# A change to a kernel

A Trainium2 kernel in Tile for eight cores. Each change is traced through the code before it is run; then its result is given, and at the end why.

## The inputs

From the reference program:

~~~python
D_MODEL = 1024
BATCH = 1
SEQ = 1024
DEPTH = 1
CHUNK = 64
Q_BLOCK = 128
DA_HEADS = 8
DA_HEAD_DIM = D_MODEL // (2 * DA_HEADS)
DA_WIDTH = DA_HEADS * 2 * DA_HEAD_DIM
ML_HEADS = 8
ML_WIDTH = D_MODEL
ML_HEAD_DIM = ML_WIDTH // ML_HEADS
CONV_K = 4
N_BUCKETS = 32
MAX_DISTANCE = 128
NORM_EPS = 1e-6
SUBLN_EPS = 1e-5
HEAD_LN_EPS = 1e-5
NEG_INF = -1e30
IN_SIZES = (DA_WIDTH, DA_WIDTH, DA_WIDTH, DA_WIDTH,
            ML_WIDTH, ML_WIDTH, ML_WIDTH, ML_WIDTH, ML_WIDTH,
            ML_HEADS, ML_HEADS, D_MODEL, D_MODEL)
D_IN = 4 * DA_WIDTH + 5 * ML_WIDTH + 2 * ML_HEADS + 2 * D_MODEL
kernel_name = "hybrid_diffattn_mlstm_gated_block"
_drawn_inputs = setup_float32
def setup_float32(seed: int = 0) -> dict:
    key = jax.random.key(0)
    ks = jax.random.split(key, 18)
    b_if = jnp.stack([
        _normal(ks[8], (DEPTH, ML_HEADS), 0.1),
        jnp.linspace(3.0, 6.0, ML_HEADS, dtype=jnp.float32)[None, :] + _normal(ks[9], (DEPTH, ML_HEADS), 0.1),
    ], axis=1)
    return {
        "x": _normal(ks[0], (BATCH, SEQ, D_MODEL), 1.0),
        "norm_w": 1.0 + _normal(ks[1], (DEPTH, D_MODEL), 0.02),
        "w_in": _normal(ks[2], (DEPTH, D_MODEL, D_IN), D_MODEL ** -0.5),
        "lam": _normal(ks[3], (DEPTH, 4, DA_HEAD_DIM), 0.1),
        "subln_w": 1.0 + _normal(ks[4], (DEPTH, 2 * DA_HEAD_DIM), 0.02),
        "rel_bias": _normal(ks[5], (N_BUCKETS, DA_HEADS), 0.1),
        "conv_w": _normal(ks[6], (DEPTH, 2, CONV_K, ML_WIDTH), CONV_K ** -0.5),
        "conv_b": _normal(ks[7], (DEPTH, 2, ML_WIDTH), 0.02),
        "b_if": b_if,
        "mh_w": 1.0 + _normal(ks[10], (DEPTH, ML_WIDTH), 0.02),
        "b_gate": _normal(ks[11], (DEPTH, 2, D_MODEL), 0.02),
        "w_pa": _normal(ks[12], (DEPTH, DA_WIDTH, D_MODEL), DA_WIDTH ** -0.5),
        "w_pm": _normal(ks[13], (DEPTH, ML_WIDTH, D_MODEL), ML_WIDTH ** -0.5),
        "w_out": _normal(ks[14], (DEPTH, D_MODEL, D_MODEL), D_MODEL ** -0.5),
        "norm_final": 1.0 + _normal(ks[15], (D_MODEL,), 0.02),
    }
def setup_float32(seed=0):
    import zlib
    import numpy as np
    out = dict(_drawn_inputs(seed))
    spreads = {}
    factors = {'norm_w': 4.098,
     'lam': 8.0,
     'subln_w': 28.683,
     'rel_bias': 3.353,
     'conv_b': 64.0,
     'mh_w': 37.419,
     'b_gate': 8.0,
     'norm_final': 8.171}
    for name, (base, spread) in spreads.items():
        noise = np.random.default_rng([zlib.crc32(name.encode()), seed]).standard_normal(out[name].shape)
        drawn = base * np.exp(spread * noise) if base else spread * noise
        out[name] = jnp.asarray(drawn.astype(out[name].dtype))
    for name, factor in factors.items():
        out[name] = (out[name] * factor).astype(out[name].dtype)
    return out
def setup_inputs():
    return {k: jnp.asarray(v).astype(jnp.bfloat16) for k, v in setup_float32(0).items()}
~~~

## The kernel

This version passes the check below.

~~~python
import math
import ml_dtypes
import numpy as np
import concourse.bass as bass
from concourse import mybir
from concourse.kernels.custom_comms.mesh import tile_mesh_allgather_device, tile_mesh_alltoall_device
ALL = ("core_a", "core_b", "hbm")
GROUPS = [list(range(8))]
BF = mybir.dt.bfloat16
F16 = mybir.dt.float16
F32 = mybir.dt.float32
ALU = mybir.AluOpType
ACT = mybir.ActivationFunctionType
AX = mybir.AxisListType
BIG = 1e30
def input_shard_spec():
    return {
        "rel_bias": (None, ALL),
        "conv_w": (None, None, None, ALL),
        "conv_b": (None, None, ALL),
        "mh_w": (None, ALL),
        "b_gate": (None, None, ALL),
    }
def _bucket(rel):
    n = abs(rel)
    b = 16 if rel > 0 else 0
    if n < 8:
        return b + n
    large = 8
    for k, edge in enumerate((12, 16, 23, 32, 46, 64, 91)):
        if n >= edge:
            large = 9 + k
    return b + min(large, 15)
def _consts():
    bf = ml_dtypes.bfloat16
    eye = np.eye(128, dtype=np.float32)
    oh = np.zeros((128, 384), np.float32)
    for j in range(384):
        oh[_bucket(j - 255), j] = 1.0
    cb = np.concatenate([eye, eye[::-1]], axis=1).astype(bf)
    tri = np.triu(np.ones((128, 128), np.float32))
    cf = np.concatenate([eye, tri, (1.0 - tri) * BIG], axis=1).astype(np.float32)
    pair = eye + np.roll(eye, 64, axis=1)
    cf = np.concatenate([cf, pair], axis=1).astype(np.float32)
    sel = np.zeros((8, 16), np.float32)
    for h in range(8):
        sel[h, h] = 1.0
        sel[h, 8 + h] = 1.0
    return cb, cf, eye.astype(np.float16), sel, oh[0:32].astype(bf)
def kernel(tc, ins, outs):
    nc = tc.nc
    out = outs[0]
    cb_np, cf_np, e16_np, sel_np, oh_np = _consts()
    d_oh = nc.inline_tensor(oh_np, name="c_oh")
    d_cb = nc.inline_tensor(cb_np, name="c_bf")
    d_cf = nc.inline_tensor(cf_np, name="c_f32")
    d_e16 = nc.inline_tensor(e16_np, name="c_e16")
    d_sel = nc.inline_tensor(sel_np, name="c_sel")
    x, w_in = ins["x"], ins["w_in"]
    import contextlib
    es = contextlib.ExitStack()
    with es:
        cp = es.enter_context(tc.sbuf_pool(name="cp", bufs=1))
        wk = es.enter_context(tc.sbuf_pool(name="wk", bufs=2))
        sm = es.enter_context(tc.sbuf_pool(name="sm", bufs=3))
        dp = es.enter_context(tc.tile_pool(name="dp", bufs=1, space=bass.MemoryType.DRAM))
        pL = es.enter_context(tc.psum_pool(name="pL", bufs=2))
        pP = es.enter_context(tc.psum_pool(name="pP", bufs=2))
        pT = es.enter_context(tc.psum_pool(name="pT", bufs=2))
        es.enter_context(tc.manual_schedule(engines={mybir.EngineType.SP}))
        xr = x[0].rearrange("(b p) d -> p b d", p=128)
        wr = w_in[0].rearrange("(k p) c -> p k c", p=128)
        xb = [cp.tile([128, 4, 1024], BF, name="xb%d" % h) for h in range(2)]
        W = {}
        for n in ("daq", "dak", "mlq", "mlk", "daz", "mlo", "mlz"):
            W[n] = cp.tile([128, 8, 128], BF, name="w_" + n, tag="w_" + n)
        wv = cp.tile([128, 8, 272], BF, name="wv")
        cb = cp.tile([128, 256], BF, name="cb")
        oh_t = cp.tile([32, 384], BF, name="oh_t")
        e16 = cp.tile([128, 128], F16, name="e16")
        cf = cp.tile([128, 512], F32, name="cf")
        ident, J, oh = cb[:, 0:128], cb[:, 128:256], oh_t[:]
        id32, tri32, nmask, pair = cf[:, 0:128], cf[:, 128:256], cf[:, 256:384], cf[:, 384:512]
        nh = cp.tile([128, 8], F32, name="nh")
        nc.gpsimd.memset(nh[:], -0.5)
        warm = cp.tile([128, 1], F32, name="warm")
        nc.gpsimd.memset(warm[:], 1.0)
        nc.gpsimd.tensor_tensor(out=warm[:], in0=warm[:], in1=nh[:, 0:1], op=ALU.pow)
        nc.sync.dma_start(out=xb[0][:, 0:1, :], in_=xr[:, 0:1, :])
        rb = cp.tile([32, 1], BF, name="rb")
        nc.scalar.dma_start(out=rb[:], in_=ins["rel_bias"][:, :])
        nc.scalar.dma_start(out=oh_t[:], in_=d_oh[:, :])
        nc.scalar.dma_start(out=e16[:], in_=d_e16[:, :])
        nc.sync.dma_start(out=xb[0][:, 1:2, :], in_=xr[:, 1:2, :])
        sv = cp.tile([22, 128], BF, name="sv")
        nc.scalar.dma_start(out=sv[0:8, :], in_=ins["norm_w"][0].rearrange("(k p) -> k p", p=128))
        nc.sync.dma_start(out=xb[0][:, 2:4, :], in_=xr[:, 2:4, :])
        nc.scalar.dma_start(out=cb[:], in_=d_cb[:, :])
        pid = nc.sync.partition_id()
        def wload(dst, sec_off):
            nc.sync.dma_start(out=dst, in_=wr[:, :, bass.ds(sec_off + pid * 128, 128)])
        wload(W["daq"][:], 0)
        wload(W["dak"][:], 1024)
        tp = pP.tile([1, 384], F32, tag="proj")
        nc.tensor.matmul(tp[:], lhsT=rb[:], rhs=oh, start=True, stop=True)
        t0 = cp.tile([1, 1], F32, name="t0")
        nc.vector.tensor_copy(out=t0[:], in_=tp[:, 0:1])
        ts = cp.tile([1, 384], BF, name="ts")
        nc.vector.tensor_scalar(out=ts[:], in0=tp[:], scalar1=t0[:, 0:1], scalar2=None, op0=ALU.subtract)
        td = dp.tile([1, 384], BF, name="td")
        wload(wv[:, :, 0:128], 2048)
        nc.sync.dma_start(out=td[:], in_=ts[:])
        wload(wv[:, :, 128:256], 6144)
        nc.sync.dma_start(out=wv[:, :, 256:272], in_=wr[:, :, 9216:9232])
        nc.sync.dma_start(out=xb[1][:, 0:2, :], in_=xr[:, 4:6, :])
        nc.sync.dma_start(out=xb[1][:, 2:4, :], in_=xr[:, 6:8, :])
        trev = cp.tile([128, 256], BF, name="trev")
        tda = td[:]
        nc.sync.dma_start(out=trev[:], in_=bass.AP(tda.tensor, tda.offset, [[1, 128], [1, 256]]))
        nc.vector.memset(trev[64:128, 192:256], -BIG)
        wload(W["daz"][:], 3072)
        nc.sync.dma_start(out=sv[8:9, :], in_=ins["subln_w"][:, :])
        nc.sync.dma_start(out=sv[9:10, :], in_=ins["mh_w"][:, :])
        nc.sync.dma_start(out=sv[10:12, :], in_=ins["b_gate"][0])
        nc.sync.dma_start(out=sv[12:20, :], in_=ins["conv_w"][0].rearrange("a j c -> (a j) c"))
        nc.sync.dma_start(out=sv[20:22, :], in_=ins["conv_b"][0])
        cbr = cp.tile([1, 128], BF, name="cbr")
        nc.sync.dma_start(out=cbr[:], in_=ins["conv_b"][0, 1:2, :])
        ones1 = cp.tile([1, 512], BF, name="ones1")
        nc.gpsimd.memset(ones1[:], 1.0)
        lamt = cp.tile([128, 256], BF, name="lamt")
        nc.sync.dma_start(out=lamt[:], in_=ins["lam"][0].rearrange("a h -> (a h)").partition_broadcast(128))
        wload(W["mlq"][:], 4096)
        nc.sync.dma_start(out=cf[:], in_=d_cf[:, :])
        selt = cp.tile([128, 16], F32, name="selt")
        nc.sync.dma_start(out=selt[:], in_=d_sel[bass.ds(pid, 1), :].broadcast_to([128, 16]))
        bif = cp.tile([128, 16], BF, name="bif")
        nc.sync.dma_start(out=bif[:], in_=ins["b_if"][0].rearrange("a h -> (a h)").partition_broadcast(128))
        wload(W["mlk"][:], 5120)
        wload(W["mlo"][:], 7168)
        wload(W["mlz"][:], 8192)
        wpa = cp.tile([128, 8, 1024], BF, name="wpa")
        wpm = cp.tile([128, 8, 1024], BF, name="wpm")
        wo = cp.tile([128, 8, 1024], BF, name="wo")
        for t, src in ((wpa, "w_pa"), (wpm, "w_pm"), (wo, "w_out")):
            nc.sync.dma_start(out=t[:], in_=ins[src][0].rearrange("(k p) c -> p k c", p=128))
        xo = cp.tile([128, 2, 512], BF, name="xo")
        nfb = cp.tile([128, 512], BF, name="nfb")
        for c2 in range(2):
            ps_ = slice(64 * c2, 64 * c2 + 64)
            cs_ = slice(512 * c2, 512 * c2 + 512)
            nc.sync.dma_start(out=nfb[ps_, :], in_=ins["norm_final"][cs_].partition_broadcast(64))
            for h in range(2):
                nc.sync.dma_start(out=xo[ps_, h, :], in_=x[0, bass.ds(h * 512 + pid * 64, 64), cs_])
        svp = pT.tile([128, 22], BF, tag="tr")
        nc.tensor.transpose(svp[:, 0:8], sv[0:8, :], ident[0:8, 0:8])
        svt = cp.tile([128, 8], F32, name="svt")
        nc.vector.tensor_copy(out=svt[:], in_=svp[:, 0:8])
        nwb = svt[:].unsqueeze(2).broadcast_to([128, 8, 128])
        xT = cp.tile([128, 8, 1024], F16, name="xT")
        ss = cp.tile([128, 8], F32, name="ss")
        rs = cp.tile([128, 8], F32, name="rs")
        def x_sq(b):
            junk = wk.tile([128, 1024], BF, tag="aT")
            nc.scalar.activation(out=junk[:], in_=xb[b // 4][:, b % 4, :], func=ACT.Square, accum_out=ss[:, b:b + 1])
            nc.gpsimd.tensor_scalar(out=rs[:, b:b + 1], in0=ss[:, b:b + 1], scalar1=1.0 / 1024, scalar2=1e-6, op0=ALU.mult, op1=ALU.add)
            nc.gpsimd.tensor_tensor(out=rs[:, b:b + 1], in0=rs[:, b:b + 1], in1=nh[:, 0:1], op=ALU.pow)
        def x_tr(b):
            xin = xb[b // 4][:, b % 4, :]
            dg = wk.tile([128, 128], F16, tag="yn")
            nc.vector.tensor_scalar(out=dg[:], in0=e16[:], scalar1=rs[:, b:b + 1], scalar2=None, op0=ALU.mult)
            tr = pL.tile([128, 8, 128], F32, tag="L", name="xt%d" % b)
            for k in range(8):
                nc.tensor.matmul(tr[:, k, :], lhsT=xin[:, k * 128:(k + 1) * 128], rhs=dg[:], start=True, stop=True)
            return tr
        def x_out(b, tr, nd):
            nc.vector.tensor_tensor(out=xT[:, 0:nd, b * 128:(b + 1) * 128], in0=tr[:, 0:nd, :], in1=nwb[:, 0:nd, :], op=ALU.mult)
            for k in range(nd, 8):
                nc.scalar.activation(out=xT[:, k, b * 128:(b + 1) * 128], in_=tr[:, k, :], func=ACT.Copy, scale=svt[:, k:k + 1])
        ET = mybir.EngineType
        def x_half(hf, nd):
            with tc.manual_schedule(engines={ET.Pool, ET.DVE, ET.Activation, ET.PE}):
                bl = list(range(4 * hf, 4 * hf + 4))
                for b in bl:
                    x_sq(b)
                trs = {bl[0]: x_tr(bl[0]), bl[1]: x_tr(bl[1])}
                for b in bl:
                    x_out(b, trs[b], nd)
                    if b + 2 in bl:
                        trs[b + 2] = x_tr(b + 2)
        x_half(0, 8)
        def projT(wt, half):
            ps = pP.tile([128, 512], F32, tag="proj")
            for k in range(8):
                nc.tensor.matmul(ps[:], lhsT=wt[:, k, :], rhs=xT[:, k, half * 512:(half + 1) * 512], start=(k == 0), stop=(k == 7))
            return ps
        HS = [slice(0, 512), slice(512, 1024)]
        qT = cp.tile([128, 1024], F16, name="qT")
        kT = cp.tile([128, 1024], F16, name="kT")
        vda = cp.tile([128, 8, 128], BF, name="vda")
        vml = cp.tile([128, 8, 129], BF, name="vml")
        nc.gpsimd.memset(vml[:, :, 128:129], 1.0)
        ifr = cp.tile([128, 8, 16], F32, name="ifr")
        def proj_qk(hf):
            ps = projT(W["daq"], hf)
            nc.scalar.mul(qT[:, HS[hf]], ps[:], 0.125)
            ps = projT(W["dak"], hf)
            nc.scalar.copy(out=kT[:, HS[hf]], in_=ps[:])
        def proj_v(hf):
            for b in range(4 * hf, 4 * hf + 4):
                ps = pP.tile([128, 272], F32, tag="proj")
                for k in range(8):
                    nc.tensor.matmul(ps[:], lhsT=xT[:, k, b * 128:(b + 1) * 128], rhs=wv[:, k, :], start=(k == 0), stop=(k == 7))
                nc.vector.tensor_copy(out=ifr[:, b, :], in_=ps[:, 256:272])
                nc.scalar.copy(out=vda[:, b, :], in_=ps[:, 0:128])
                nc.scalar.copy(out=vml[:, b, 0:128], in_=ps[:, 128:256])
        szA = cp.tile([128, 1024], BF, name="szA")
        szM = cp.tile([128, 1024], BF, name="szM")
        def silu_part(sz, wname, hf):
            ps = projT(W[wname], hf)
            th = wk.tile([128, 512], F32, tag="th")
            nc.scalar.activation(out=th[:], in_=ps[:], func=ACT.Tanh, scale=0.5)
            nc.vector.scalar_tensor_tensor(out=sz[:, HS[hf]], in0=th[:], scalar=1.0, in1=ps[:], op0=ALU.add, op1=ALU.mult)
        proj_qk(0)
        proj_v(0)
        x_half(1, 8)
        svq = pT.tile([128, 22], BF, tag="tr")
        nc.tensor.transpose(svq[:], sv[:], ident[0:22, 0:22])
        sw_ = cp.tile([128, 22], F32, name="sw_")
        nc.vector.tensor_copy(out=sw_[:], in_=svq[:])
        subw = cp.tile([128, 1], F32, name="subw")
        nc.gpsimd.tensor_scalar(out=subw[:], in0=sw_[:, 8:9], scalar1=0.4, scalar2=0.0, op0=ALU.mult, op1=ALU.add)
        mhw = cp.tile([128, 1], F32, name="mhw")
        nc.gpsimd.tensor_scalar(out=mhw[:], in0=sw_[:, 9:10], scalar1=0.25, scalar2=0.0, op0=ALU.mult, op1=ALU.add)
        hbg = cp.tile([128, 2], F32, name="hbg")
        nc.gpsimd.tensor_scalar(out=hbg[:], in0=sw_[:, 10:12], scalar1=0.5, scalar2=0.0, op0=ALU.mult, op1=ALU.add)
        lp = cp.tile([128, 2, 64], F32, name="lp")
        l4 = lamt[:].rearrange("p (a b h) -> p a b h", a=2, b=2)
        nc.vector.tensor_tensor(out=lp[:], in0=l4[:, :, 0, :], in1=l4[:, :, 1, :], op=ALU.mult)
        ls = cp.tile([128, 2], F32, name="ls")
        nc.vector.tensor_reduce(out=ls[:], in_=lp[:], axis=AX.X, op=ALU.add)
        le = cp.tile([128, 2], F32, name="le")
        nc.scalar.activation(out=le[:], in_=ls[:], func=ACT.Exp)
        nlam = cp.tile([128, 1], F32, name="nlam")
        nc.vector.scalar_tensor_tensor(out=nlam[:], in0=le[:, 1:2], scalar=0.2, in1=le[:, 0:1], op0=ALU.subtract, op1=ALU.subtract)
        yaT = cp.tile([128, 8, 128], BF, name="yaT")
        ssA = cp.tile([128, 8], F32, name="ssA")
        la = cp.tile([128, 8], F32, name="la")
        yos = {}
        def da_block(i):
            nk = (i + 1) * 128
            P, l = [], []
            if i < 4:
                L = pL.tile([128, 2, 512], F32, tag="L", name="L_%d" % i)
                Ls = [L[:, 0, :], L[:, 1, :]]
            else:
                Ls = [pL.tile([128, 1024], F32, tag="L", name="L%d_%d" % (p, i)) for p in range(2)]
            for c0 in range(0, nk, 512):
                cw = min(512, nk - c0)
                for p in range(2):
                    pr = slice(64 * p, 64 * p + 64)
                    nc.tensor.matmul(Ls[p][:, c0:c0 + cw], lhsT=qT[pr, i * 128:(i + 1) * 128], rhs=kT[pr, c0:c0 + cw], start=True, stop=False, skip_group_check=True)
            for p in range(2):
                for kb in range(max(0, i - 1), i + 1):
                    o = 128 * (kb - i + 1)
                    nc.tensor.matmul(Ls[p][:, kb * 128:(kb + 1) * 128], lhsT=J, rhs=trev[:, o:o + 128], start=False, stop=True, skip_group_check=True)
            nm = sm.tile([128, 2], F32, tag="nm")
            if i < 4:
                nc.vector.tensor_reduce(out=nm[:], in_=L[:, :, 0:nk], axis=AX.X, op=ALU.max, negate=True)
            for p in range(2):
                if i >= 4:
                    nc.vector.tensor_reduce(out=nm[:, p:p + 1], in_=Ls[p][:, 0:nk], axis=AX.X, op=ALU.max, negate=True)
                pt = wk.tile([128, 1024], BF, tag="P%d" % p)
                l1 = sm.tile([128, 1], F32, tag="l1")
                lt = la[:, i:i + 1] if p == 0 else l1[:]
                nc.scalar.activation(out=pt[:, 0:nk], in_=Ls[p][:, 0:nk], func=ACT.Exp, bias=nm[:, p:p + 1], accum_out=lt)
                P.append(pt)
                l.append(lt)
            cc = sm.tile([128, 1], F32, tag="cc")
            nc.vector.reciprocal(out=cc[:], in_=l[1])
            nc.vector.scalar_tensor_tensor(out=cc[:], in0=cc[:], scalar=nlam[:, 0:1], in1=l[0], op0=ALU.mult, op1=ALU.mult)
            at = wk.tile([128, 1024], BF, tag="attn")
            nc.vector.scalar_tensor_tensor(out=at[:, 0:nk], in0=P[1][:, 0:nk], scalar=cc[:, 0:1], in1=P[0][:, 0:nk], op0=ALU.mult, op1=ALU.add)
            tr = pT.tile([128, 8, 128], BF, tag="tr")
            for kb in range(i + 1):
                nc.tensor.transpose(tr[:, kb, :], at[:, kb * 128:(kb + 1) * 128], ident)
            aT = wk.tile([128, 8, 128], BF, tag="aT")
            nc.scalar.copy(out=aT[:, 0:i + 1, :], in_=tr[:, 0:i + 1, :])
            yo = pT.tile([128, 128], F32, tag="tr")
            for kb in range(i + 1):
                nc.tensor.matmul(yo[:], lhsT=aT[:, kb, :], rhs=vda[:, kb, :], start=(kb == 0), stop=(kb == i))
            jk = wk.tile([128, 128], BF, tag="jk")
            nc.scalar.activation(out=jk[:], in_=yo[:], func=ACT.Square, accum_out=ssA[:, i:i + 1])
            if i % 4 == 0:
                yos[i // 4] = cp.tile([128, 4, 128], F32, name="yos%d" % (i // 4), tag="yos")
            nc.scalar.copy(out=yos[i // 4][:, i % 4, :], in_=yo[:])
        def da_norm(b0, nb):
            bsl, j0 = slice(b0, b0 + nb), b0 % 4
            el = sm.tile([128, 4], F32, tag="el")
            nc.vector.scalar_tensor_tensor(out=el[:, 0:nb], in0=la[:, bsl], scalar=1.28e-3, in1=la[:, bsl], op0=ALU.mult, op1=ALU.mult)
            nc.vector.tensor_tensor(out=el[:, 0:nb], in0=el[:, 0:nb], in1=ssA[:, bsl], op=ALU.add)
            nc.vector.tensor_scalar(out=el[:, 0:nb], in0=el[:, 0:nb], scalar1=1.0 / 128, scalar2=None, op0=ALU.mult)
            nc.gpsimd.tensor_tensor(out=el[:, 0:nb], in0=el[:, 0:nb], in1=nh[:, 0:nb], op=ALU.pow)
            yt = pT.tile([128, 4, 128], BF, tag="tr")
            for j in range(nb):
                yn = wk.tile([128, 128], BF, tag="yn")
                nc.vector.tensor_scalar(out=yn[:], in0=yos[b0 // 4][:, j0 + j, :], scalar1=el[:, j:j + 1], scalar2=None, op0=ALU.mult)
                nc.tensor.transpose(yt[:, j, :], yn[:], ident)
            nc.vector.scalar_tensor_tensor(out=yaT[:, bsl, :], in0=yt[:, 0:nb, :], scalar=subw[:, 0:1], in1=szA[:, b0 * 128:(b0 + nb) * 128].rearrange("p (b t) -> p b t", t=128), op0=ALU.mult, op1=ALU.mult)
        def exchange(src, w, dt, nm):
            dst = cp.tile([128, 8, w], dt, name=nm)
            tile_mesh_alltoall_device(tc, dst[:], src, replica_groups=GROUPS, stream=nm)
            return dst
        yaR, ymR, gR = {}, {}, {}
        G = {}
        def ml_gates():
            ifb = cp.tile([128, 8, 16], F32, name="ifb")
            nc.gpsimd.tensor_tensor(out=ifb[:], in0=ifr[:], in1=bif[:].unsqueeze(1).broadcast_to([128, 8, 16]), op=ALU.add)
            nc.gpsimd.tensor_tensor(out=ifb[:], in0=ifb[:], in1=selt[:].unsqueeze(1).broadcast_to([128, 8, 16]), op=ALU.mult)
            g2 = cp.tile([128, 8, 2], F32, name="g2")
            nc.vector.tensor_reduce(out=g2[:], in_=ifb[:].rearrange("p b (g h) -> p b g h", g=2), axis=AX.X, op=ALU.add)
            ig, fg = g2[:, :, 0], g2[:, :, 1]
            ab = cp.tile([128, 8], F32, name="ab")
            nc.scalar.activation(out=ab[:], in_=fg, func=ACT.Abs)
            nc.scalar.activation(out=ab[:], in_=ab[:], func=ACT.Exp, scale=-1.0)
            nc.scalar.activation(out=ab[:], in_=ab[:], func=ACT.Ln, bias=1.0)
            lf = cp.tile([128, 8], F32, name="lf")
            nc.vector.scalar_tensor_tensor(out=lf[:], in0=fg, scalar=0.0, in1=ab[:], op0=ALU.min, op1=ALU.subtract)
            lfx = cp.tile([128, 8], F32, name="lfx")
            zz = cp.tile([128, 8], F32, name="zz")
            nc.gpsimd.memset(zz[:], 0.0)
            nc.gpsimd.memset(lfx[:, 0:1], 0.0)
            nc.vector.tensor_tensor_scan(out=lfx[:, 1:8], data0=lf[:, 0:7], data1=zz[:, 0:7], initial=0.0, op0=ALU.add, op1=ALU.add)
            ones32 = cp.tile([128, 128], F32, name="ones32")
            nc.gpsimd.memset(ones32[:], 1.0)
            Bp = pT.tile([128, 8], F32, tag="tr")
            nc.tensor.matmul(Bp[:], lhsT=tri32, rhs=lf[:], start=True, stop=False)
            nc.tensor.matmul(Bp[:], lhsT=ones32[:], rhs=lfx[:], start=False, stop=True)
            Bs = cp.tile([128, 8], F32, name="Bs")
            nc.vector.tensor_copy(out=Bs[:], in_=Bp[:])
            a_ = cp.tile([128, 8], F32, name="a_")
            nc.vector.tensor_tensor(out=a_[:], in0=ig, in1=Bs[:], op=ALU.subtract)
            ah = cp.tile([128, 3, 8], BF, name="ah")
            ar = cp.tile([128, 2, 8], F32, name="ar")
            nc.vector.tensor_copy(out=ah[:, 0, :], in_=a_[:])
            nc.vector.tensor_tensor(out=ar[:, 0, :], in0=a_[:], in1=ah[:, 0, :], op=ALU.subtract)
            nc.vector.tensor_copy(out=ah[:, 1, :], in_=ar[:, 0, :])
            nc.vector.tensor_tensor(out=ar[:, 1, :], in0=ar[:, 0, :], in1=ah[:, 1, :], op=ALU.subtract)
            nc.vector.tensor_copy(out=ah[:, 2, :], in_=ar[:, 1, :])
            G.update(Bs=Bs, a_=a_, ah=ah)
        def ml_gates2():
            Bs, a_, ah = G["Bs"], G["a_"], G["ah"]
            zb = cp.tile([128, 512], BF, name="zb")
            nc.gpsimd.memset(zb[:], 0.0)
            Mbc = cp.tile([128, 1024], F32, name="Mbc")
            for hf in range(2):
                ap_ = pL.tile([128, 4, 128], F32, tag="L", name="ap%d" % hf)
                for b in range(4):
                    for j in range(3):
                        nc.tensor.matmul(ap_[:, b, :], lhsT=ah[:, j, 4 * hf + b:4 * hf + b + 1].broadcast_to([128, 128]), rhs=ident, start=(j == 0), stop=(j == 2))
                nc.vector.tensor_tensor_scan(out=Mbc[:, HS[hf]], data0=ap_[:].rearrange("p b t -> p (b t)"), data1=zb[:], initial=(0.0 if hf == 0 else Mbc[:, 511:512]), op0=ALU.max, op1=ALU.max)
            Mr = Mbc[0:1, :]
            Mcp = pT.tile([128, 8], F32, tag="tr")
            for b in range(8):
                nc.tensor.transpose(Mcp[:, b:b + 1], Mr[:, b * 128:(b + 1) * 128], id32[0:1, 0:1])
            emt = cp.tile([128, 8], F32, name="emt")
            nc.vector.tensor_tensor(out=emt[:], in0=Mcp[:], in1=Bs[:], op=ALU.add)
            nc.scalar.activation(out=emt[:], in_=emt[:], func=ACT.Exp, scale=-1.0)
            Mb3 = Mbc[:].rearrange("p (b t) -> p b t", t=128)
            ac = cp.tile([128, 8], F32, name="ac")
            nc.gpsimd.tensor_scalar(out=ac[:], in0=a_[:], scalar1=1.0, scalar2=math.log(0.25 * 128 ** -0.5), op0=ALU.mult, op1=ALU.add)
            wsx = cp.tile([128, 8], F32, name="wsx")
            nc.gpsimd.tensor_tensor(out=wsx[:], in0=ac[:], in1=Mb3[:, :, 127], op=ALU.subtract)
            nc.scalar.activation(out=wsx[:], in_=wsx[:], func=ACT.Exp)
            dec = cp.tile([128, 8], F32, name="dec")
            nc.gpsimd.tensor_tensor(out=dec[:, 1:8], in0=Mb3[:, 0:7, 127], in1=Mb3[:, 1:8, 127], op=ALU.subtract)
            nc.scalar.activation(out=dec[:, 1:8], in_=dec[:, 1:8], func=ACT.Exp)
            Mm = cp.tile([128, 8, 128], F32, name="Mm")
            for hf in range(2):
                nc.gpsimd.tensor_tensor(out=Mm[:, 4 * hf:4 * hf + 4, :], in0=Mb3[:, 4 * hf:4 * hf + 4, :], in1=nmask.unsqueeze(1).broadcast_to([128, 4, 128]), op=ALU.add)
            G.update(emt=emt, Mb3=Mb3, ac=ac, wsx=wsx, dec=dec, Mm=Mm)
        raws = {"mlq": cp.tile([128, 1027], F32, name="rawmlq"), "mlk": cp.tile([128, 1027], F16, name="rawmlk")}
        sil = {n: cp.tile([128, 1024], BF, name="sil" + n) for n in ("mlq", "mlk")}
        for n in raws:
            nc.gpsimd.memset(raws[n][:, 0:3], 0.0)
        cdg = cp.tile([128, 4, 128], F16, name="cdg")
        for j in range(4):
            nc.vector.tensor_scalar(out=cdg[:, j, :], in0=e16[:], scalar1=sw_[:, 16 + j:17 + j], scalar2=None, op0=ALU.mult)
        def conv_silu(n, base, hf):
            raw = raws[n]
            ps = projT(W[n], hf)
            nc.scalar.copy(out=raw[:, 3 + hf * 512:3 + hf * 512 + 512], in_=ps[:])
            if n == "mlq":
                acc = wk.tile([128, 512], F32, tag="acc" + n)
                bi = 20 + (base - 12) // 4
                tap = [sw_[:, base + j:base + j + 1] for j in range(4)]
                rw = [raw[:, j + hf * 512:j + hf * 512 + 512] for j in range(4)]
                nc.vector.tensor_scalar(out=acc[:], in0=rw[3], scalar1=tap[3], scalar2=sw_[:, bi:bi + 1], op0=ALU.mult, op1=ALU.add)
                for j in range(3):
                    nc.vector.scalar_tensor_tensor(out=acc[:], in0=rw[j], scalar=tap[j], in1=acc[:], op0=ALU.mult, op1=ALU.add)
            else:
                acc = pP.tile([128, 512], F32, tag="proj")
                nc.tensor.matmul(acc[:], lhsT=cbr[:], rhs=ones1[:], start=True, stop=False)
                for j in range(4):
                    nc.tensor.matmul(acc[:], lhsT=cdg[:, j, :], rhs=raw[:, j + hf * 512:j + hf * 512 + 512], start=False, stop=(j == 3))
            th = wk.tile([128, 512], F32, tag="th")
            nc.scalar.activation(out=th[:], in_=acc[:], func=ACT.Tanh, scale=0.5)
            nc.vector.scalar_tensor_tensor(out=sil[n][:, HS[hf]], in0=th[:], scalar=1.0, in1=acc[:], op0=ALU.add, op1=ALU.mult)
        kw = cp.tile([128, 8, 128], BF, name="kw")
        qe = cp.tile([128, 8, 128], BF, name="qe")
        we = cp.tile([128, 8, 128], BF, name="we")
        sw = we
        oz = szM
        Cs = cp.tile([128, 129], F32, name="Cs")
        ymT = cp.tile([128, 8, 128], BF, name="ymT")
        carry = {}
        def ml_front(hf):
            mq, mk = sil["mlq"], sil["mlk"]
            bl = list(range(4 * hf, 4 * hf + 4))
            bsl = slice(4 * hf, 4 * hf + 4)
            Mb3 = G["Mb3"]
            for b in bl:
                if b:
                    nc.scalar.activation(out=qe[:, b, :], in_=Mb3[:, b, :], func=ACT.Exp, scale=-1.0, bias=Mb3[:, b - 1, 127:128])
                nc.scalar.activation(out=we[:, b, :], in_=G["Mm"][:, b, :], func=ACT.Exp, scale=-1.0, bias=G["ac"][:, b:b + 1])
            tr = pT.tile([128, 4, 128], BF, tag="tr")
            for j, b in enumerate(bl):
                nc.tensor.transpose(tr[:, j, :], mk[:, b * 128:(b + 1) * 128], ident)
            nc.vector.tensor_tensor(out=kw[:, bsl, :], in0=tr[:], in1=G["wsx"][:, bsl].unsqueeze(2).broadcast_to([128, 4, 128]), op=ALU.mult)
            sp = pT.tile([128, 4, 128], F32, tag="tr")
            for j, b in enumerate(bl):
                bs = slice(b * 128, (b + 1) * 128)
                nc.tensor.matmul(sp[:, j, :], lhsT=mk[:, bs], rhs=mq[:, bs], start=True, stop=True)
            nc.vector.tensor_tensor(out=sw[:, bsl, :], in0=sp[:], in1=we[:, bsl, :], op=ALU.mult)
            lo = max(1, 4 * hf)
            nc.vector.tensor_tensor(out=qe[:, lo:4 * hf + 4, :], in0=qe[:, lo:4 * hf + 4, :], in1=mq[:, lo * 128:(4 * hf + 4) * 128].rearrange("p (b t) -> p b t", t=128), op=ALU.mult)
        def ml_oz(hf):
            ps = projT(W["mlo"], hf)
            th = wk.tile([128, 512], F32, tag="th")
            nc.scalar.activation(out=th[:], in_=ps[:], func=ACT.Tanh, scale=0.5)
            silu_part(szM, "mlz", hf)
            nc.vector.scalar_tensor_tensor(out=oz[:, HS[hf]], in0=th[:], scalar=1.0, in1=szM[:, HS[hf]], op0=ALU.add, op1=ALU.mult)
        def ml_chunks(hf):
            hs = cp.tile([128, 4, 129], F32, name="hs%d" % hf, tag="hs")
            bst = cp.tile([128, 4, 6], F32, name="bst%d" % hf)
            mv = cp.tile([128, 4, 2], F32, name="mv%d" % hf)
            bsl = slice(4 * hf, 4 * hf + 4)
            for j in range(4):
                b = 4 * hf + j
                hp = pT.tile([128, 129], F32, tag="tr")
                nc.tensor.matmul(hp[:], lhsT=sw[:, b, :], rhs=vml[:, b, :], start=True, stop=(b == 0))
                if b > 0:
                    nc.tensor.matmul(hp[:], lhsT=qe[:, b, :], rhs=carry["C"][:], start=False, stop=True)
                if b < 7:
                    up = pT.tile([128, 129], F32, tag="tr")
                    nc.tensor.matmul(up[:], lhsT=kw[:, b, :], rhs=vml[:, b, :], start=True, stop=True)
                    if b == 0:
                        nc.vector.tensor_copy(out=Cs[:], in_=up[:])
                    else:
                        nc.vector.scalar_tensor_tensor(out=Cs[:], in0=Cs[:], scalar=G["dec"][:, b:b + 1], in1=up[:], op0=ALU.mult, op1=ALU.add)
                    Cb = wk.tile([128, 129], BF, tag="Cb")
                    nc.vector.tensor_copy(out=Cb[:], in_=Cs[:])
                    carry["C"] = Cb
                nc.scalar.copy(out=hs[:, j, :], in_=hp[:])
                nc.vector.bn_stats(out=bst[:, j, :], in_=hs[:, j, 0:128])
                nc.vector.bn_aggr(out=mv[:, j, :], in_=bst[:, j, :])
            d2 = cp.tile([128, 4], F32, name="d2%d" % hf)
            nc.scalar.activation(out=d2[:], in_=hs[:, :, 128], func=ACT.Abs)
            nc.vector.tensor_tensor(out=d2[:], in0=d2[:], in1=G["emt"][:, bsl], op=ALU.max)
            nc.vector.tensor_scalar(out=d2[:], in0=d2[:], scalar1=1e18, scalar2=1e-5 ** 0.5, op0=ALU.min, op1=ALU.mult)
            nc.vector.tensor_tensor(out=d2[:], in0=d2[:], in1=d2[:], op=ALU.mult)
            nc.vector.tensor_tensor(out=d2[:], in0=d2[:], in1=mv[:, :, 1], op=ALU.add)
            nc.gpsimd.tensor_tensor(out=d2[:], in0=d2[:], in1=nh[:, 0:4], op=ALU.pow)
            yt = pT.tile([128, 4, 128], BF, tag="tr")
            for j in range(4):
                hn = wk.tile([128, 128], BF, tag="yn")
                nc.vector.tensor_scalar(out=hn[:], in0=hs[:, j, 0:128], scalar1=mv[:, j, 0:1], scalar2=d2[:, j:j + 1], op0=ALU.subtract, op1=ALU.mult)
                nc.tensor.transpose(yt[:, j, :], hn[:], ident)
            nc.vector.scalar_tensor_tensor(out=ymT[:, bsl, :], in0=yt[:], scalar=mhw[:, 0:1], in1=oz[:, HS[hf]].rearrange("p (b t) -> p b t", t=128), op0=ALU.mult, op1=ALU.mult)
        def send_y(hf):
            bsl = slice(4 * hf, 4 * hf + 4)
            v = lambda t: t[:, bsl, :].rearrange("p b t -> p (b t)").rearrange("p (s r) -> p s r", r=64)
            return v
        def load_gates():
            for n, o, off in (("ga", "daq", 9232), ("gm", "dak", 10256)):
                W[n] = cp.tile([128, 8, 128], BF, name="w_" + n, tag="w_" + o)
                wload(W[n][:], off)
        def gates(hf):
            gT = cp.tile([128, 8, 128], F16, name="gT%d" % hf, tag="gT")
            for g, n in ((0, "ga"), (1, "gm")):
                ps = projT(W[n], hf)
                nc.scalar.activation(out=gT[:, :, g * 64:(g + 1) * 64], in_=ps[:].rearrange("p (s r) -> p s r", r=64), func=ACT.Tanh, scale=0.5, bias=hbg[:, g:g + 1])
            gR[hf] = exchange(gT[:], 128, F16, "gR%d" % hf)
        def out_m(hf):
            pp = pL.tile([128, 8, 64], F32, tag="L", name="pm%d" % hf)
            for c in range(8):
                for k in range(8):
                    nc.tensor.matmul(pp[:, c, :], lhsT=wpm[:, k, c * 128:(c + 1) * 128], rhs=ymR[hf][:, k, :], start=(k == 0), stop=(k == 7))
            t = wk.tile([128, 8, 64], F32, tag="accmlk")
            nc.vector.scalar_tensor_tensor(out=t[:], in0=gR[hf][:, :, 64:128], scalar=1.0, in1=pp[:], op0=ALU.add, op1=ALU.mult)
            return t
        def out_stage(hf, tm):
            ta = wk.tile([128, 8, 64], F32, tag="accmlq")
            mT = wk.tile([128, 8, 64], BF, tag="P0")
            for q in range(2):
                qs = slice(4 * q, 4 * q + 4)
                pp = pP.tile([128, 4, 64], F32, tag="proj")
                for c in range(4 * q, 4 * q + 4):
                    for k in range(8):
                        nc.tensor.matmul(pp[:, c - 4 * q, :], lhsT=wpa[:, k, c * 128:(c + 1) * 128], rhs=yaR[hf][:, k, :], start=(k == 0), stop=(k == 7))
                nc.vector.scalar_tensor_tensor(out=ta[:, qs, :], in0=gR[hf][:, qs, 0:64], scalar=1.0, in1=pp[:], op0=ALU.add, op1=ALU.mult)
                nc.vector.tensor_tensor(out=mT[:, qs, :], in0=ta[:, qs, :], in1=tm[:, qs, :], op=ALU.add)
            po = pL.tile([128, 512], F32, tag="L", name="po%d" % hf)
            for k in range(8):
                for c2 in range(2):
                    nc.tensor.matmul(po[64 * c2:64 * c2 + 64, :], lhsT=mT[:, k, :], rhs=wo[:, k, HS[c2]], start=(k == 0), stop=(k == 7))
            hres = wk.tile([128, 512], F32, tag="tmq")
            fs = sm.tile([128, 2], F32, tag="fs")
            jf = wk.tile([128, 512], BF, tag="aT")
            fp = pT.tile([128, 1], F32, tag="tr")
            QS = [slice(0, 256), slice(256, 512)]
            for q in range(2):
                nc.vector.scalar_tensor_tensor(out=hres[:, QS[q]], in0=po[:, QS[q]], scalar=0.5, in1=xo[:, hf, QS[q]], op0=ALU.mult, op1=ALU.add)
                nc.scalar.activation(out=jf[:, QS[q]], in_=hres[:, QS[q]], func=ACT.Square, accum_out=fs[:, q:q + 1])
                nc.tensor.matmul(fp[:], lhsT=pair, rhs=fs[:, q:q + 1], start=(q == 0), stop=(q == 1))
            f2 = sm.tile([128, 1], F32, tag="f2")
            nc.vector.tensor_scalar(out=f2[:], in0=fp[:], scalar1=1.0 / 1024, scalar2=1e-6, op0=ALU.mult, op1=ALU.add)
            nc.gpsimd.tensor_tensor(out=f2[:], in0=f2[:], in1=nh[:, 0:1], op=ALU.pow)
            orow = out[0, HS[hf], :].rearrange("(R r) c -> r R c", r=64)
            for q in range(2):
                ob = wk.tile([128, 256], BF, tag="attn")
                nc.vector.scalar_tensor_tensor(out=ob[:], in0=hres[:, QS[q]], scalar=f2[:, 0:1], in1=nfb[:, QS[q]], op0=ALU.mult, op1=ALU.mult)
                oall = cp.tile([128, 8, 256], BF, name="oall%d%d" % (hf, q), tag="xb%d" % ((hf + q) % 2))
                tile_mesh_allgather_device(tc, oall[:], ob[:], "R p f -> S p R f", replica_groups=GROUPS, stream="o%d%d" % (hf, q))
                for c2 in range(2):
                    co = 512 * c2 + 256 * q
                    (nc.sync if c2 == 0 else nc.scalar).dma_start(out=orow[:, :, co:co + 256], in_=oall[64 * c2:64 * c2 + 64, :, :])
        silu_part(szA, "daz", 0)
        da_block(0)
        da_block(1)
        proj_v(1)
        ml_gates()
        da_block(2)
        conv_silu("mlk", 16, 0)
        conv_silu("mlq", 12, 0)
        da_block(3)
        ml_gates2()
        da_norm(0, 4)
        yaR[0] = exchange(send_y(0)(yaT), 64, BF, "yaR0")
        ml_front(0)
        proj_qk(1)
        load_gates()
        ml_oz(0)
        ml_chunks(0)
        ymR[0] = exchange(send_y(0)(ymT), 64, BF, "ymR0")
        da_block(4)
        silu_part(szA, "daz", 1)
        conv_silu("mlk", 16, 1)
        conv_silu("mlq", 12, 1)
        da_block(5)
        ml_oz(1)
        ml_front(1)
        da_block(6)
        ml_chunks(1)
        ymR[1] = exchange(send_y(1)(ymT), 64, BF, "ymR1")
        da_norm(4, 3)
        da_block(7)
        da_norm(7, 1)
        yaR[1] = exchange(send_y(1)(yaT), 64, BF, "yaR1")
        gates(0)
        gates(1)
        tm = out_m(0)
        out_stage(0, tm)
        tm = out_m(1)
        out_stage(1, tm)
~~~

## The check

Each version is built for the chip and then run in the instruction-level simulator with its race detector on. The run must end, and the outputs must be finite and agree with the reference within bounds. A version can fail by a data race, a semaphore race, a deadlock, NaN or inf, wrong values, a read of memory that it has not written, or a refusal by the build. The simulator fills memory that was never written with NaN and refuses most reads of bytes that still belong to an earlier tile. Tile gives a tile its slot at its first write; tiles of one tag take their slots in the order in which the code first writes them, while other ready work may be reordered; a deadlock over slots is found when the kernel is built.

## Change 1, to the kernel above

~~~diff
--- before.py
+++ after.py
@@ -72,7 +72,7 @@
         wr = w_in[0].rearrange("(k p) c -> p k c", p=128)
         xb = [cp.tile([128, 4, 1024], BF, name="xb%d" % h) for h in range(2)]
         W = {}
-        for n in ("daq", "dak", "mlq", "mlk", "daz", "mlo", "mlz"):
+        for n in ("daq", "dak", "mlq", "mlk", "daz", "mlo"):
             W[n] = cp.tile([128, 8, 128], BF, name="w_" + n, tag="w_" + n)
         wv = cp.tile([128, 8, 272], BF, name="wv")
         cb = cp.tile([128, 256], BF, name="cb")
@@ -138,6 +138,7 @@
         nc.sync.dma_start(out=bif[:], in_=ins["b_if"][0].rearrange("a h -> (a h)").partition_broadcast(128))
         wload(W["mlk"][:], 5120)
         wload(W["mlo"][:], 7168)
+        W["mlz"] = cp.tile([128, 8, 128], BF, name="w_mlz", tag="w_mlz")
         wload(W["mlz"][:], 8192)
         wpa = cp.tile([128, 8, 1024], BF, name="wpa")
         wpm = cp.tile([128, 8, 1024], BF, name="wpm")
@@ -178,15 +179,28 @@
             for k in range(nd, 8):
                 nc.scalar.activation(out=xT[:, k, b * 128:(b + 1) * 128], in_=tr[:, k, :], func=ACT.Copy, scale=svt[:, k:k + 1])
         ET = mybir.EngineType
+        wm = cp.tile([128, 512], BF, name="wm", tag="yos")
+        nc.vector.memset(wm[:], 1.0)
+        wps = pT.tile([128, 512], F32, tag="tr", name="wps")
+        def pe_busy(n):
+            for _ in range(n):
+                nc.tensor.matmul(wps[:], lhsT=wm[:, 0:128], rhs=wm[:], start=True, stop=True)
         def x_half(hf, nd):
             with tc.manual_schedule(engines={ET.Pool, ET.DVE, ET.Activation, ET.PE}):
                 bl = list(range(4 * hf, 4 * hf + 4))
                 for b in bl:
                     x_sq(b)
-                trs = {bl[0]: x_tr(bl[0]), bl[1]: x_tr(bl[1])}
+                if hf == 0:
+                    pe_busy(12)
+                trs = {bl[0]: x_tr(bl[0])}
+                if hf == 0:
+                    pe_busy(2)
+                trs[bl[1]] = x_tr(bl[1])
                 for b in bl:
                     x_out(b, trs[b], nd)
                     if b + 2 in bl:
+                        if hf == 0:
+                            pe_busy(2)
                         trs[b + 2] = x_tr(b + 2)
         x_half(0, 8)
         def projT(wt, half):
@@ -202,10 +216,16 @@
         nc.gpsimd.memset(vml[:, :, 128:129], 1.0)
         ifr = cp.tile([128, 8, 16], F32, name="ifr")
         def proj_qk(hf):
-            ps = projT(W["daq"], hf)
-            nc.scalar.mul(qT[:, HS[hf]], ps[:], 0.125)
-            ps = projT(W["dak"], hf)
-            nc.scalar.copy(out=kT[:, HS[hf]], in_=ps[:])
+            for n, dst, sc in (("daq", qT, 0.125), ("dak", kT, 1.0)):
+                if hf == 0:
+                    ps = pP.tile([128, 512], F32, tag="proj")
+                    for q in range(2):
+                        cs = slice(256 * q, 256 * q + 256)
+                        for k in range(8):
+                            nc.tensor.matmul(ps[:, cs], lhsT=W[n][:, k, :], rhs=xT[:, k, cs], start=(k == 0), stop=(k == 7))
+                else:
+                    ps = projT(W[n], hf)
+                nc.scalar.mul(dst[:, HS[hf]], ps[:], sc)
         def proj_v(hf):
             for b in range(4 * hf, 4 * hf + 4):
                 ps = pP.tile([128, 272], F32, tag="proj")
@@ -447,12 +467,13 @@
             bsl = slice(4 * hf, 4 * hf + 4)
             for j in range(4):
                 b = 4 * hf + j
-                hp = pT.tile([128, 129], F32, tag="tr")
+                pr_, tg = (pT, "tr") if hf == 0 else (pL, "L")
+                hp = pr_.tile([128, 129], F32, tag=tg, name="hp%d" % b)
                 nc.tensor.matmul(hp[:], lhsT=sw[:, b, :], rhs=vml[:, b, :], start=True, stop=(b == 0))
                 if b > 0:
                     nc.tensor.matmul(hp[:], lhsT=qe[:, b, :], rhs=carry["C"][:], start=False, stop=True)
                 if b < 7:
-                    up = pT.tile([128, 129], F32, tag="tr")
+                    up = pr_.tile([128, 129], F32, tag=tg, name="up%d" % b)
                     nc.tensor.matmul(up[:], lhsT=kw[:, b, :], rhs=vml[:, b, :], start=True, stop=True)
                     if b == 0:
                         nc.vector.tensor_copy(out=Cs[:], in_=up[:])
@@ -471,7 +492,7 @@
             nc.vector.tensor_tensor(out=d2[:], in0=d2[:], in1=d2[:], op=ALU.mult)
             nc.vector.tensor_tensor(out=d2[:], in0=d2[:], in1=mv[:, :, 1], op=ALU.add)
             nc.gpsimd.tensor_tensor(out=d2[:], in0=d2[:], in1=nh[:, 0:4], op=ALU.pow)
-            yt = pT.tile([128, 4, 128], BF, tag="tr")
+            yt = pr_.tile([128, 4, 128], BF, tag=tg, name="ymt%d" % hf)
             for j in range(4):
                 hn = wk.tile([128, 128], BF, tag="yn")
                 nc.vector.tensor_scalar(out=hn[:], in0=hs[:, j, 0:128], scalar1=mv[:, j, 0:1], scalar2=d2[:, j:j + 1], op0=ALU.subtract, op1=ALU.mult)
@@ -492,7 +513,7 @@
                 nc.scalar.activation(out=gT[:, :, g * 64:(g + 1) * 64], in_=ps[:].rearrange("p (s r) -> p s r", r=64), func=ACT.Tanh, scale=0.5, bias=hbg[:, g:g + 1])
             gR[hf] = exchange(gT[:], 128, F16, "gR%d" % hf)
         def out_m(hf):
-            pp = pL.tile([128, 8, 64], F32, tag="L", name="pm%d" % hf)
+            pp = pP.tile([128, 8, 64], F32, tag="proj", name="pm%d" % hf)
             for c in range(8):
                 for k in range(8):
                     nc.tensor.matmul(pp[:, c, :], lhsT=wpm[:, k, c * 128:(c + 1) * 128], rhs=ymR[hf][:, k, :], start=(k == 0), stop=(k == 7))
@@ -504,13 +525,13 @@
             mT = wk.tile([128, 8, 64], BF, tag="P0")
             for q in range(2):
                 qs = slice(4 * q, 4 * q + 4)
-                pp = pP.tile([128, 4, 64], F32, tag="proj")
+                pp = pL.tile([128, 4, 64], F32, tag="L", name="pa%d%d" % (hf, q))
                 for c in range(4 * q, 4 * q + 4):
                     for k in range(8):
                         nc.tensor.matmul(pp[:, c - 4 * q, :], lhsT=wpa[:, k, c * 128:(c + 1) * 128], rhs=yaR[hf][:, k, :], start=(k == 0), stop=(k == 7))
                 nc.vector.scalar_tensor_tensor(out=ta[:, qs, :], in0=gR[hf][:, qs, 0:64], scalar=1.0, in1=pp[:], op0=ALU.add, op1=ALU.mult)
                 nc.vector.tensor_tensor(out=mT[:, qs, :], in0=ta[:, qs, :], in1=tm[:, qs, :], op=ALU.add)
-            po = pL.tile([128, 512], F32, tag="L", name="po%d" % hf)
+            po = pP.tile([128, 512], F32, tag="proj", name="po%d" % hf)
             for k in range(8):
                 for c2 in range(2):
                     nc.tensor.matmul(po[64 * c2:64 * c2 + 64, :], lhsT=mT[:, k, :], rhs=wo[:, k, HS[c2]], start=(k == 0), stop=(k == 7))
@@ -561,10 +582,10 @@
         ml_oz(1)
         ml_front(1)
         da_block(6)
+        da_block(7)
         ml_chunks(1)
         ymR[1] = exchange(send_y(1)(ymT), 64, BF, "ymR1")
         da_norm(4, 3)
-        da_block(7)
         da_norm(7, 1)
         yaR[1] = exchange(send_y(1)(yaT), 64, BF, "yaR1")
         gates(0)
~~~

### Trace

1. The diff, in order.
- `W["mlz"]`: its `cp.tile` call moves to just before its `wload`; name and tag stay `w_mlz`.
- `wm` (cp, [128,512] BF, tag `yos`) and `wps` (pT, tag `tr`, one bank) are new. `pe_busy` adds 12, 2, 2 and 2 matmuls in `x_half(0, 8)`.
- `proj_qk(0)`: each PSUM tile is filled as two groups of 256 columns; the `kT` copy becomes a `mul` by 1.0.
- `ml_chunks(1)`: `hp`, `up` and `yt` move from pT/`tr` to pL/`L`.
- `out_m`: `pp` moves from `L` to `proj`. `out_stage`: `pp` moves from `proj` to `L`, and `po` from `L` to `proj`.
- `da_block(7)` moves ahead of `ml_chunks(1)` and `da_norm(4, 3)`.

2. `mlz`. First read: `silu_part(szM, "mlz", hf)` in `ml_oz(0)`. First write: `wload(W["mlz"][:], 8192)`, which follows the new `cp.tile` line directly. The slot comes at the first write, so the SP sequence is the same. The dictionary key exists before every lookup.

3. Space and shape of `wm`. Tag `yos` has one buffer, sized by `yos0` at 4×128×4 = 2048 bytes per partition; `wm` needs 512×2 = 1024. SBUF does not grow. Tag order is `wm`, `yos0`, `yos1`. Could `yos0` overwrite `wm` while PE reads it? `yos0` is first written by `nc.scalar.copy(out=yos[i // 4][:, i % 4, :], in_=yo[:])` in `da_block(0)`. Tile holds that write until every accessor of `wm` has finished. All 18 `pe_busy` matmuls are traced in `x_half(0, 8)`, because every call sits under `hf == 0`; none occurs after `da_block(0)`. No matmul needs `yos0`, so the wait cannot close on itself.

4. Who fills `wm` before the first matmul? `nc.vector.memset(wm[:], 1.0)` covers all 512 columns on 128 partitions; `lhsT=wm[:, 0:128]` is bf16 [128,128] and `rhs` is bf16 [128,512], giving [128,512] F32 = 2048 bytes, exactly one bank. Tile orders DVE's memset before PE. The operands are legal.

5. `wps` in `tr` (two slots). Order by hand: `svp` in one slot, `wps` in the other, then `svq` reuses a released slot. `svp` is released after `nc.vector.tensor_copy(out=svt[:], in_=svp[:, 0:8])`, and that copy does not depend on `wps`. `wps` is released after its 18th matmul. Nothing reads `wps`; each matmul starts with `start=True`, and the Trainium skill's tensor-engine page says matmuls start and complete in program order, so the repeated writes on one full-array tile are ordered.

6. Could the manual order inside `x_half(0, 8)` lock? PE order: 12 busy, `x_tr(0)`, 2 busy, `x_tr(1)`, 2 busy, `x_tr(2)`, 2 busy, `x_tr(3)`. DVE order: scale for `dg` 0, `dg` 1, `x_out(0)`, `dg` 2, `x_out(1)`, `dg` 3, `x_out(2)`, `x_out(3)`. `xt2` needs `xt0` released by `x_out(0)`, which is earlier on DVE and needs only `xt0`. `dg` has two `yn` buffers: `dg` 2 waits for the `x_tr(0)` matmuls, which are earlier on PE. The busy matmuls wait on `wm` and on a `tr` slot only. The chain always points backwards.

7. `proj_qk(0)`. Loop: q=0 covers columns 0..255, k=0 start, k=7 stop; then q=1 covers 256..511. Question: does the second `start=True` damage the first half? The PSUM page of the Trainium skill says first_mm clears bits over the whole bank and not data. Group 0 has had its last matmul, so nothing more accumulates there; group 1's k=1..7 find the bits of their own columns set. ACT then reads both halves intact. `xT[:, k, cs]` with `cs` up to 511 lies in blocks 0..3, all written by `x_half(0, 8)`. `mul` by 1.0 gives the same `kT`. For hf=1, `projT` remains.

8. `ml_chunks(1)` on `L` (two slots of two banks; 129 F32 = 516 bytes fit one bank). The order is `hp4, up4, hp5, up5, hp6, up6, hp7, ymt1`. `hp4` is freed by `nc.scalar.copy(out=hs[:, j, :], in_=hp[:])`; `up4` by the `Cs` update. `hp5`'s second matmul needs the `Cb` of b=4, coming from `up4`, not from a later tile. Trip b=6: `up6` waits for `up5`/`hp5` release, both achieved earlier. Trip b=7 has no `up`; `ymt1` takes the slot freed by `hp6` or `up6`. `ymt1` is 4×128×2 = 1024 bytes, bf16, as the transpose input is. `pr_` and `tg` are still bound after the loop. For hf=0 the tags stay `tr`.

9. Does an `L` slot last used by `da_block(7)` with unstopped groups spoil `hp4`? `hp4` opens with `start=True`, clearing the bank's bits on all four quadrants. The earlier sequence `da_block(3)` then `ap_` (no `skip_group_check`) is the same kind of reuse, and each accumulation has its own start. No stale sum survives.

10. Moving `da_block(7)`. It writes `la[:, 7]`, `ssA[:, 7]` and `yos[1][:, 3, :]`. `yos[1]` was created at i=4. `da_norm(4, 3)` reads columns 4..6 and j 0..2, so the early write is disjoint; `da_norm(7, 1)` still follows. `tr` sequence: `tr7`, `yo7`, then `yt` for (4,3) and (7,1); each is freed by its own consumer. `L0_7` and `L1_7` are freed by their Exp, before `hp4` needs a slot. No result of `ml_chunks(1)` feeds `da_block(7)`. Exchange order `ymR1`, `yaR1`, `gR0`, `gR1` is unchanged.

11. Output tail. `proj` order: four gate tiles, `pm0`, `po0`, `pm1`, `po1`. `pm0` is freed by its product with `gR[0]`; `gR[0]` comes from `gT`, written from earlier `proj` tiles. `po0` needs `mT`, which needs `pa00`, `pa01` and `tm`, never `pm1`. `L` order: `ymt1`, `pa00`, `pa01`, `pa10`, `pa11`, each freed by its `ta` product. `gT` has one buffer, so `gT1` waits on exchange `gR0`, as its tag already required. `pm` is 8×64×4 = 2048 bytes, one bank; `pa` 1024; `po` 2048.

12. `po` interleaves c2=0 on partitions 0..63 and c2=1 on 64..127. The starts clear different quadrants, so the two groups in one bank do not disturb each other; the move of pool changes only the bank.

13. Weighing. No fault was followed to a failure. The riskiest new access is `wm` sharing the `yos` slot and `wps` holding a `tr` slot; `if hf == 0:` confines their last use to before `da_block(0)`. Second is `hp`/`up` cycling through two `L` slots, closed by the copy to `hs` and the `Cs` update. The forecast is a pass, with a residual doubt over slot order under the scheduler.

Verdict before the run: it passes the check (chance of passing: 88 in 100).

### Result

The version passed the check.

## Why change 1 passed

A near version deadlocked:

~~~text
concourse.bass_interp.DeadlockException: Deadlock detected!
Tile oall00_1576 (needed by I-1579, InstRemoteDMABroadcastHostgenTriggerAnt from custom_comms/mesh.py::135) is waiting for a slot of tag 'xb0' of pool 'cp' (bufs=1); all of that tag's slots are held by xb0_116.
Tile oall01_1588 (needed by I-1591, InstRemoteDMABroadcastHostgenTriggerAnt from custom_comms/mesh.py::135) is waiting for a slot of tag 'xb1' of pool 'cp' (bufs=1); all of that tag's slots are held by xb1_117.
Tile wm_207 (needed by I-208, InstMemset from kernel.py::183) is waiting for a slot of tag 'w_mlz' of pool 'cp' (bufs=1); all of that tag's slots are held by w_mlz_184.
[cut]
~~~

From that version to this one:

~~~diff
--- before.py
+++ after.py
@@ -180,5 +180,5 @@
                 nc.scalar.activation(out=xT[:, k, b * 128:(b + 1) * 128], in_=tr[:, k, :], func=ACT.Copy, scale=svt[:, k:k + 1])
         ET = mybir.EngineType
-        wm = cp.tile([128, 512], BF, name="wm", tag="w_mlz")
+        wm = cp.tile([128, 512], BF, name="wm", tag="yos")
         nc.vector.memset(wm[:], 1.0)
         wps = pT.tile([128, 512], F32, tag="tr", name="wps")
~~~

The easiest place to break was the slot lent to the warm-up operand `wm`. Tag `yos` has one buffer, and `nc.vector.memset(wm[:], 1.0)` is its first write in code order; `yos0` is written only later, in `da_block(0)`. So `wm` gets the slot at once. `if hf == 0:` keeps all 18 busy matmuls inside `x_half(0, 8)`, after which `wm` is released and `yos0` follows.

The near version differs only in `tag="w_mlz"`. There `wload(W["mlz"][:], 8192)` comes before the memset, so `w_mlz_184` holds the only slot, and `wm_207`, needed by the InstMemset `I-208`, waits for it. That slot frees after the last `silu_part(szM, "mlz", hf)`, in `ml_oz(1)`, whose `projT` reads `xT`. But the slot also needs the reader in `ml_oz(0)`, whose `xT` comes from the `x_tr` calls of `x_half(0, 8)`, which the manual order puts on PE behind `pe_busy(12)`, which reads `wm`: a closed circle. The `oall00` and `oall01` lines are likely downstream: `xb0` and `xb1` stay held because `x_tr` never reads them. The message is cut, so it does not print the whole circle.

The deciding rule, a given rule of Tile that the message bears out: a slot is taken at the first write, in code order within a tag, and is freed after the last use.

The trace in hindsight. The forecast was right. Step 3 decided it: tag order `wm`, `yos0`, `yos1`, with every use of `wm` ahead of `yos0`. Step 6 supplied the engine order.

Three phrases are false. Step 3, "No matmul needs `yos0`": the `wpa` matmuls read `yaR`, which descends from `yos0` through `da_norm`; the true fact is that none of the 18 busy matmuls needs it. Step 11, "each freed by its `ta` product": of the five `L` tiles listed, four are; `ymt1` is freed by the product written to `ymT`. Step 6, "needs only `xt0`": `x_out(0)` also reads `nwb`, a view of `svt`, whose copy is traced before `x_half(0, 8)`. None of the three changes the conclusion.

The pass settles, for the build and the simulator, the slot-order doubt of step 13 and the `L` reuse of steps 8 and 9. Timing on a chip is not run.

To carry over. When a new tile borrows a one-buffer tag, check which tile of that tag is written first in the code, and whether releasing it depends on work that the manual engine order queues behind the new tile's own readers.
